# A change to a kernel

A Trainium2 kernel in Tile. Each change is traced through the code before it is run; then its result is given, and at the end why.

## The inputs

From the reference program:

~~~python
D_MODEL = 1024
BATCH = 1
SEQ = 256
DEPTH = 2
D_MIX = D_MODEL
HEAD_DIM = 64
M_WIDTH = D_MIX // 2
M_HEAD_DIM = 128
M_HEADS = M_WIDTH // M_HEAD_DIM
M_CHUNK = 64
CONV_W = 4
B_WIDTH = D_MIX // 4
B_HEADS = B_WIDTH // HEAD_DIM
MOBA_BLOCK = 256
MOBA_TOPK = 3
N_WIDTH = D_MIX // 4
N_HEADS = N_WIDTH // HEAD_DIM
CMP_LEN = 32
CMP_STRIDE = 16
CMP_HIDDEN = 128
SEL_BLOCK = 64
SEL_TOPK = 16
WINDOW = 512
Q_BLOCK = 64
D_FF = 4 * D_MODEL
ROPE_THETA = 500000.0
ROT_DIM = HEAD_DIM // 4
NORM_EPS = 1e-6
NEG = -1e30
BIG = 1e9
SPLITS = ((M_WIDTH,) * 4 + (M_HEADS, M_HEADS)
          + (B_WIDTH,) * 3
          + (N_WIDTH,) + (HEAD_DIM,) * 6
          + (3 * N_HEADS,))
D_IN = sum(SPLITS)
SPLIT_POINTS = tuple(int(v) for v in np.cumsum(SPLITS)[:-1])
GRID_W = 64
CTX_LEN = 256
N_MIXERS = 2
N_HEADS_2 = 8
N_KV_HEADS = 2
HEAD_DIM_2 = D_MODEL // N_HEADS_2
KV_REP = N_HEADS_2 // N_KV_HEADS
QKV_DIM = (N_HEADS_2 + 2 * N_KV_HEADS) * HEAD_DIM_2
Q_BLOCK_2 = 128
N_MOD = 6
def setup_inputs(seed=0):
    out = dict(first_inputs(seed))
    for name, value in second_inputs(seed + 1).items():
        if name != "x":
            out[name + "_2"] = value
    return out
def setup_inputs(seed=0):
    import zlib
    import numpy as np
    out = dict(_drawn_inputs(seed))
    spreads = {}
    factors = {'m_norm': 5.06,
     'moba_qk_norm': 8.0,
     'nsa_q_norm': 8.0,
     'nsa_k_norm': 8.0,
     'cmp_pe': 8.0,
     'norm_mix': 3.067,
     'ctx_2': 4.45,
     'norm1_gain_2': 8.0,
     'norm2_gain_2': 8.0,
     'q_norm_gain_2': 8.0,
     'k_norm_gain_2': 8.0,
     'attn_sinks_2': 8.0}
    for name, (base, spread) in spreads.items():
        noise = np.random.default_rng([zlib.crc32(name.encode()), seed]).standard_normal(out[name].shape)
        drawn = base * np.exp(spread * noise) if base else spread * noise
        out[name] = __import__('jax').numpy.asarray(drawn.astype(out[name].dtype))
    for name, factor in factors.items():
        out[name] = (out[name] * factor).astype(out[name].dtype)
    return out
~~~

## The kernel

This version passes the check below. Parts that the changes do not touch are left out, as marked.

~~~python
import math
from contextlib import ExitStack
import numpy as np
import concourse.bass as bass
import concourse.tile as tile
from concourse import mybir
from concourse._compat import with_exitstack
F32 = mybir.dt.float32
F32R = mybir.dt.float32r
U32 = mybir.dt.uint32
AF = mybir.ActivationFunctionType
ALU = mybir.AluOpType
AX = mybir.AxisListType
P = 128
S = 256
D = 1024
KC = 8
EPS = 1e-6
NEG = -1e30
NT = 16
class Side:
    def __init__(self, w, parts, pm, pt, t8, t2, sfx):
        self.w, self.parts, self.pm, self.pt, self.t8, self.t2, self.sfx = w, parts, pm, pt, t8, t2, sfx
class Net:
    def __init__(self, ctx, tc, io):
        self.tc, self.nc, self.io = tc, tc.nc, io
        self.cst = ctx.enter_context(tc.tile_pool(name="cst", bufs=1))
        self.sb = ctx.enter_context(tc.tile_pool(name="sb", bufs=1))
        self.ps = ctx.enter_context(tc.tile_pool(name="ps", bufs=1, space=bass.MemoryType.PSUM))
        self.dr = ctx.enter_context(tc.tile_pool(name="dr", bufs=1, space=bass.MemoryType.DRAM))
        self.bufs = {"w": 4, "ws": 4, "wb": 3, "b8": 5, "k8": 7, "k4": 4, "k2": 6, "b2": 2}
        self.pbufs = {"A": 2, "B": 2, "C": 4}
        self.uid = 0
        self.fg = Side("w", True, "C", "A", "k8", "k2", "f")
        self.bg = Side("wb", False, "B", "B", "b8", "b2", "b")
        self.consts()
    def t(self, tag, shape, dtype=F32, bufs=None):
        self.uid += 1
        return self.sb.tile(list(shape), dtype, tag=tag, name=f"{tag}_{self.uid}", bufs=bufs or self.bufs[tag])
    def p(self, tag, shape):
        self.uid += 1
        return self.ps.tile(list(shape), F32, tag=tag, name=f"ps{tag}_{self.uid}", bufs=self.pbufs[tag])
    def load(self, tag, shape, src, bufs=None):
        r = self.t(tag, shape, bufs=bufs)
        self.nc.sync.dma_start(r, src)
        return r
    def const(self, name, shape, src=None):
        r = self.cst.tile(list(shape), F32, tag=name, name="c_" + name)
        self.nc.sync.dma_start(r, self.io[name] if src is None else src)
        return r
    def consts(self):
        nc, io = self.nc, self.io
        self.ident = self.const("ident", [P, P])
        self.iota = self.const("iota", [P, P])
        self.mask_q = self.const("mask_q", [P, P])
        self.mask_k = self.const("mask_k", [P, P])
        self.mask_c = self.const("mask_c", [P, 2, 15])
        self.valid = self.const("valid", [P, 2])
        self.rope1 = self.const("rope1", [P, 2, 2, 8])
        self.rope2 = self.const("rope2", [P, 2, 2, P])
        self.neghalf = self.cst.tile([P, 16], F32, tag="neghalf", name="neghalf")
        nc.vector.memset(self.neghalf, -0.5)
        self.ones4 = self.cst.tile([4, S], F32, tag="ones4", name="ones4")
        nc.vector.memset(self.ones4, 1.0)
        self.cone = self.cst.tile([P, 1], F32, tag="cone", name="cone")
        nc.vector.memset(self.cone, 1.0)
    def rsqrt(self, ss, n, m, sfx):
        nc = self.nc
        cols = ss.shape[1]
        v = self.t("rsv" + sfx, [P, 16], bufs=2)
        r = self.t("rsr" + sfx, [P, 16], bufs=2)
        nc.vector.tensor_scalar(v[:m, :cols], ss, 1.0 / n, EPS, ALU.mult, ALU.add)
        nc.gpsimd.tensor_tensor(r[:m, :cols], v[:m, :cols], self.neghalf[:m, :cols], op=ALU.pow)
        return r[:m, :cols]
    def norm_T(self, sd, xt, scale, bias=None, dst=None):
        nc = self.nc
        ss = self.t("nss" + sd.sfx, [P, 2], bufs=2)
        xn = self.t(sd.t8, [P, 2, D])
        for b in range(2):
            nc.scalar.activation(xn[:, b], xt[:, b], AF.Square, accum_out=ss[:, b:b + 1])
        rs = self.rsqrt(ss, D, P, sd.sfx)
        for b in range(2):
            nc.vector.tensor_scalar(xn[:, b], xt[:, b], rs[:, b:b + 1], None, ALU.mult)
        if dst is None:
            tl = [self.t(sd.t8, [P, KC, S], F32R if sd.parts else F32) for _ in range(2 if sd.parts else 1)]
            dst = lambda k: (tl[0][:, k], tl[1][:, k] if sd.parts else None)
        for kp in range(KC // 2):
            pt = self.p(sd.pt, [P, 2, S])
            for j in range(2):
                for b in range(2):
                    nc.tensor.transpose(pt[:, j, b * P:(b + 1) * P], xn[:, b, (2 * kp + j) * P:(2 * kp + j + 1) * P], self.ident)
            for j in range(2):
                k = 2 * kp + j
                hi, lo = dst(k)
                sc = scale[:, k:k + 1]
                if bias is None:
                    nc.scalar.activation(hi, pt[:, j], AF.Copy, scale=sc)
                    nc.vector.scalar_tensor_tensor(lo, pt[:, j], sc, hi.bitcast(F32), ALU.mult, ALU.subtract)
                elif lo is None:
                    nc.scalar.activation(hi, pt[:, j], AF.Identity, bias=bias[:, k:k + 1], scale=sc)
                else:
                    y = self.t(sd.t2, [P, S])
                    nc.vector.tensor_scalar(y, pt[:, j], sc, bias[:, k:k + 1], ALU.mult, ALU.add)
                    self.split(hi, lo, y)
        def hT(k, b=None):
            return tuple(t if t is None or b is None else t[:, b * P:(b + 1) * P] for t in dst(k))
        return hT
    def split(self, hi, lo, src):
        self.nc.scalar.copy(hi, src)
        self.nc.vector.tensor_sub(lo, src, hi.bitcast(F32))
    def weights(self, sd, src, n=512):
        r = 1024 // n
        for i in range(src.shape[1] // r):
            raw = self.load(sd.w, [P, r, n], src[:, r * i:r * i + r, :])
            if not sd.parts:
                for j in range(r):
                    yield r * i + j, (raw[:, j], None)
                continue
            hi, lo = self.t("ws", [P, r, n], F32R), self.t("ws", [P, r, n], F32R)
            self.split(hi, lo, raw)
            for j in range(r):
                yield r * i + j, (hi[:, j], lo[:, j])
    def mac(self, out, a, b, first, last):
        (ah, al), (bh, bl) = a, b
        if bl is None:
            self.nc.tensor.matmul(out, ah, bh, start=first, stop=last)
            return
        self.nc.tensor.matmul(out, ah, bh, start=first, stop=False)
        self.nc.tensor.matmul(out, ah, bl, start=False, stop=False)
        self.nc.tensor.matmul(out, al, bh, start=False, stop=last)
    def tok(self, sd, src, hT, n=512, nk=KC):
        pk = [self.p(sd.pm, [P, n]) for _ in range(2)]
        for k, w in self.weights(sd, src, n):
            for b in range(2):
                self.mac(pk[b], hT(k, b), w, k == 0, k == nk - 1)
        return pk
    @staticmethod
    def cut(f, a, b):
        return tuple(None if t is None else t[:, a:b] for t in f)
    def block1(self, l, x):
        nc, io, sd = self.nc, self.io, self.fg
        cols = self.load("cols", [P, 2, KC], io["norm1"][l], bufs=2)
        hT = self.norm_T(sd, x, cols[:, 0])
# ... lines 144 to 155 left out
        cb = self.t("k2", [P, 32, 16])
# ... lines 157 to 192 left out
        nc.scalar.activation(em, em, AF.Exp, scale=-1.0)
# ... lines 194 to 265 left out
        sq = self.t("k4", [P, 2, 4, 128])
# ... lines 267 to 280 left out
        sq = self.t(sd.t8, [P, 2, 16, 64])
# ... lines 282 to 291 left out
        rt = self.t("k4", [P, 4, 2, 16, 8])
# ... lines 293 to 333 left out
        vc = self.t("vc", [16, 64], bufs=1)
# ... lines 335 to 347 left out
        def q_of(g, h):
            o = 64 * (h % 2)
            return (qkT[o:o + 64, h // 2] if g == 0 else qkT[o:o + 64, 4 + h // 2])
        def k_of(g, h):
            o = 64 * (h % 2)
            return qkT[o:o + 64, (2 + h // 2, 6, 7)[g]]
        sc = 64 ** -0.5
        PT = []
# ... lines 356 to 406 left out
        nc.scalar.activation(Pc, Pc, AF.Exp, scale=sc)
# ... lines 408 to 413 left out
        for h2 in range(2):
# ... lines 415 to 418 left out
            nc.vector.tensor_copy(PcT[0:15, 2 * h2:2 * h2 + 2], pt[0:15])
        def pv(o, v0, v1, pg, h, first, last):
            nc.tensor.matmul(o, v0, pg[:, h, 0:256], start=first, stop=False)
            nc.tensor.matmul(o[:, P:S], v1, pg[:, h, 256:384], start=False, stop=last)
        for kc in range(4):
            po = self.p(sd.pm, [P, S])
            for j in range(2):
                o = po[64 * j:64 * j + 64]
                if kc < 2:
                    h = 2 * kc + j
                    pv(o, bv[:, 0, h], bv[:, 1, h], PT[0], h, True, True)
                else:
                    h = 2 * (kc - 2) + j
                    nc.tensor.matmul(o, vc[0:15], PcT[0:15, h], start=True, stop=False)
                    pv(o, vsw[:, 0, 0], vsw[:, 1, 0], PT[1], h, False, False)
                    pv(o, vsw[:, 0, 1], vsw[:, 1, 1], PT[2], h, False, True)
            self.split(mh[:, 4 + kc], ml[:, 4 + kc], po)
        for n in range(2):
            pks = self.tok(sd, io["w_out"][l, n], lambda k, b: (mh[:, k, b * P:(b + 1) * P], ml[:, k, b * P:(b + 1) * P]))
            for b in range(2):
                xs = x[:, b, 512 * n:512 * n + 512]
                nc.vector.tensor_add(xs, xs, pks[b])
        hT = self.norm_T(sd, x, cols[:, 1])
        pk = [self.p(sd.pm, [P, 512]) for _ in range(4)]
        for c in range(8):
            uh, ul = self.t("k4", [P, 4, S], F32R), self.t("k4", [P, 4, S], F32R)
            for fp in range(2):
                pu = [self.p(sd.pt, [P, S]) for _ in range(2)]
                for k, w in self.weights(sd, io["w_ff1"][l, 2 * c + fp], 256):
                    for j in range(2):
                        self.mac(pu[j], self.cut(w, j * P, (j + 1) * P), hT(k), k == 0, k == KC - 1)
                for j in range(2):
                    f = 2 * fp + j
                    r = self.t("k2", [P, S])
                    nc.vector.tensor_scalar(r, pu[j], 0.0, None, ALU.max)
                    nc.scalar.activation(uh[:, f], r, AF.Square)
                    nc.gpsimd.tensor_mul(r, r, r)
                    nc.vector.tensor_sub(ul[:, f], r, uh[:, f].bitcast(F32))
            for n in range(2):
                for k, w in self.weights(sd, io["w_ff2"][l, c, n]):
                    for b in range(2):
                        o = slice(b * P, (b + 1) * P)
                        self.mac(pk[2 * n + b], (uh[:, k, o], ul[:, k, o]), w, c == 0 and k == 0, c == 7 and k == 3)
        for n in range(2):
            for b in range(2):
                xs = x[:, b, 512 * n:512 * n + 512]
                nc.vector.tensor_add(xs, xs, pk[2 * n + b])
    def ada(self, l):
        nc, io = self.nc, self.io
        last = l == 1
        cb = [self.load("kv", [P, D], io[n].partition_broadcast(P), bufs=2) for n in ("c", "c_ctx")]
        for t in cb:
            nc.scalar.activation(t, t, AF.Silu)
        mod = self.t("mod", [P, 2, 48], bufs=2)
        ab = self.load("adab", [P, 48], io["ada_b"][l], bufs=1)
        gn = self.load("gn", [P, 2, KC], io["norm2"][l], bufs=2)
        self.mod = mod
        for f in range(48):
            w = self.load("wb", [P, D], io["ada_w"][l, f])
            for s in range(2):
                if last and s == 1 and f >= 16:
                    continue
                junk = self.t("b2", [P, D], mybir.dt.bfloat16)
                nc.vector.scalar_tensor_tensor(junk, w, 1.0, cb[s], ALU.mult, ALU.mult, accum_out=mod[:, s, f:f + 1])
            yield
        for s in range(2):
            m = 16 if last and s == 1 else 48
            nc.vector.tensor_add(mod[:, s, 0:m], mod[:, s, 0:m], ab[:, 0:m])
            for j, g in ((8, 0), (32, 1)):
                if j < m:
                    nc.vector.scalar_tensor_tensor(mod[:, s, j:j + 8], mod[:, s, j:j + 8], 1.0, gn[:, g], ALU.add, ALU.mult)
    def gate(self, sd, col, n):
        nc = self.nc
        pg = self.p(sd.pt, [P, 4, P])
        for j in range(4):
            nc.tensor.matmul(pg[:, j], col[:, 4 * n + j:4 * n + j + 1].to_broadcast([P, P]), self.ident, start=True, stop=True)
        g = self.t(sd.t2, [P, 512])
        nc.scalar.copy(g, pg.rearrange("p j d -> p (j d)"))
        return g
    def qkv(self, sd, l, hT, rope, want_q=True):
        nc, io = self.nc, self.io
        h0 = 0 if want_q else 8
        nh = 10 - h0
        qs = [self.t(sd.t8, [P, nh, P]) for _ in range(2)]
        kv = self.t("kv", [P, 2, 2, S], bufs=2)
        kT, v = kv[:, 0], kv[:, 1].rearrange("p b (g d) -> p b g d", d=P)
        gq = self.load("qkg", [P, 2, P], io["qk_gain"][l].partition_broadcast(P), bufs=1)
        for n in range(0 if want_q else 2, 3):
            pks = self.tok(sd, io["w_qkv"][l, n], hT)
            for b in range(2):
                pk = pks[b].rearrange("p (a d) -> p a d", d=P)
                if n < 2:
                    nc.scalar.copy(qs[b][:, 4 * n:4 * n + 4], pk)
                else:
                    nc.scalar.copy(qs[b][:, 8 - h0:10 - h0], pk[:, 0:2])
                    nc.vector.tensor_copy(v[:, b], pk[:, 2:4])
        qT = self.t(sd.t8, [P, 8, S]) if want_q else None
        sq = self.t(sd.t8, [P, nh, P])
        for b in range(2):
            q = qs[b]
            nc.scalar.activation(sq, q, AF.Square)
            ss = self.t("qss" + sd.sfx, [P, 10], bufs=2)
            nc.vector.tensor_reduce(ss[:, 0:nh], sq, AX.X, ALU.add)
            rs = self.rsqrt(ss[:, 0:nh], P, P, sd.sfx)
            nc.vector.tensor_mul(q, q, rs[:, :, None].to_broadcast([P, nh, P]))
            if want_q:
                nc.vector.tensor_mul(q[:, 0:8], q[:, 0:8], gq[:, 0, None].to_broadcast([P, 8, P]))
            nc.vector.tensor_mul(q[:, nh - 2:nh], q[:, nh - 2:nh], gq[:, 1, None].to_broadcast([P, 2, P]))
            if rope:
                qv = q.rearrange("p n (a h f) -> p n a h f", a=2, h=2)
                tv = sq.rearrange("p n (a h f) -> p n a h f", a=2, h=2)
                sn = self.rope2[:, b, 1].rearrange("p (a h f) -> p a h f", a=2, h=2)
                for a in range(2):
                    for h in range(2):
                        nc.vector.tensor_mul(tv[:, :, a, h], qv[:, :, a, 1 - h], sn[:, a, h, None, :].rearrange("p x f -> p x f").to_broadcast([P, nh, 32]))
                nc.vector.tensor_mul(q, q, self.rope2[:, b, 0, None].to_broadcast([P, nh, P]))
                nc.vector.tensor_add(q, q, sq)
        for j in range(nh // 2):
            pt = self.p(sd.pt, [P, 2, S])
            for i in range(2):
                for b in range(2):
                    nc.tensor.transpose(pt[:, i, b * P:(b + 1) * P], qs[b][:, 2 * j + i], self.ident)
            dst = kT if j == nh // 2 - 1 else qT[:, 2 * j:2 * j + 2]
            if j % 2:
                nc.scalar.copy(dst, pt)
            else:
                nc.vector.tensor_copy(dst, pt)
        return qT, kT, v
    def attention(self, sd, qT, segs, sink=None, window=False):
        nc = self.nc
        sc = P ** -0.5
        ns = 2 * len(segs)
        nk = P * ns
        tl = [self.t(sd.t8, [P, 8, S], F32R if sd.parts else F32) for _ in range(2 if sd.parts else 1)]
        for h in range(8):
            g = h // 4
            PT = self.t("k4" if sd.parts else sd.t2, [P, ns, 2, P])
            for b in range(2):
                pS = self.p(sd.pm, [P, nk])
                for i, (kT, _) in enumerate(segs):
                    nc.tensor.matmul(pS[:, i * S:(i + 1) * S], qT[:, h, b * P:(b + 1) * P], kT[:, g], start=True, stop=True)
                if window:
                    o = S + (1 - b) * P
                    nc.vector.tensor_add(pS[:, o:o + P], pS[:, o:o + P], (self.mask_q, self.mask_k)[b])
                mx = self.t("amx" + sd.sfx, [P, 1], bufs=3)
                sm = self.t("asm" + sd.sfx, [P, 2], bufs=3)
                nc.vector.tensor_reduce(mx, pS, AX.X, ALU.max)
                if sink is None:
                    nc.vector.tensor_scalar(mx, mx, -sc, None, ALU.mult)
                else:
                    nc.vector.tensor_scalar(mx, mx, sc, sink[:, h:h + 1], ALU.mult, ALU.max)
                    nc.vector.tensor_scalar(mx, mx, -1.0, None, ALU.mult)
                Pm = self.t(sd.t2, [P, nk])
                nc.scalar.activation(Pm, pS, AF.Exp, bias=mx, scale=sc, accum_out=sm[:, 0:1])
                if sink is not None:
                    nc.scalar.activation(sm[:, 1:2], sink[:, h:h + 1], AF.Exp, bias=mx)
                    nc.vector.tensor_add(sm[:, 0:1], sm[:, 0:1], sm[:, 1:2])
                nc.vector.reciprocal(sm[:, 0:1], sm[:, 0:1])
                nc.vector.tensor_scalar(Pm, Pm, sm[:, 0:1], None, ALU.mult)
                pt = self.p(sd.pt, [P, ns, P])
                for i in range(ns):
                    nc.tensor.transpose(pt[:, i], Pm[:, i * P:(i + 1) * P], self.ident)
                if b:
                    nc.scalar.copy(PT[:, :, b], pt)
                else:
                    nc.vector.tensor_copy(PT[:, :, b], pt)
            po = self.p(sd.pm, [P, S])
            for i in range(ns):
                nc.tensor.matmul(po, segs[i // 2][1][:, i % 2, g], PT[:, i].rearrange("p b t -> p (b t)"), start=i == 0, stop=i == ns - 1)
            if sd.parts:
                self.split(tl[0][:, h], tl[1][:, h], po)
            else:
                nc.scalar.copy(tl[0][:, h], po)
        return lambda k, b: tuple(None if t is None else t[:, k, b * P:(b + 1) * P] for t in (tl + [None])[:2])
    def attn_out(self, sd, l, oT, gcol, xt):
        nc = self.nc
        for n in range(2):
            g = self.gate(sd, gcol, n)
            pks = self.tok(sd, self.io["w_o"][l, n], oT)
            for b in range(2):
                t = self.t(sd.t2, [P, 512])
                nc.vector.tensor_mul(t, pks[b], g)
                xs = xt[:, b, 512 * n:512 * n + 512]
                nc.vector.tensor_add(xs, xs, t)
    def top16(self, v, iu, src, tmp):
        nc = self.nc
        nc.vector.max(out=v[:, 0:8], in_=src)
        nc.vector.max_index(out=iu[:, 0:8], in_max=v[:, 0:8], in_values=src)
        nc.vector.match_replace(out=tmp, in_to_replace=v[:, 0:8], in_values=src, imm_value=-3e38)
        nc.vector.max(out=v[:, 8:16], in_=tmp)
        nc.vector.max_index(out=iu[:, 8:16], in_max=v[:, 8:16], in_values=tmp)
    def route(self, sd, l, hT):
        nc, io = self.nc, self.io
        sk = self.load("sk", [P, 2, P], io["sub_keys"][l], bufs=1)
        qT = [self.t(sd.t8, [P, 8, S]) for _ in range(2)]
        for n in range(8):
            po = [self.p(sd.pm, [P, S]) for _ in range(2)]
            for k, w in self.weights(sd, io["w_q"][l, n], 256):
                for f in range(2):
                    self.mac(po[f], self.cut(w, f * P, (f + 1) * P), hT(k), k == 0, k == KC - 1)
            for f in range(2):
                nc.scalar.copy(qT[n // 4][:, 2 * (n % 4) + f], po[f])
        ss = []
        for b in range(2):
            s = self.t(sd.t8, [P, 16, P])
            for q in range(4):
                pS = self.p(sd.pm, [P, 4, P])
                for j in range(4):
                    hh = 4 * q + j
                    nc.tensor.matmul(pS[:, j], qT[hh // 8][:, hh % 8, b * P:(b + 1) * P], sk[:, hh % 2], start=True, stop=True)
                nc.scalar.copy(s[:, 4 * q:4 * q + 4], pS)
            ss.append(s)
        out = []
        for s in ss:
            room = self.t(sd.t8, [P, 2048])
            def cut(a, n, k, dtype=F32):
                r = room[:, a:a + n]
                return (r if dtype is F32 else r.bitcast(dtype)).rearrange("p (h k) -> p h k", k=k)
            v, iu, fi = cut(0, 256, 16), cut(256, 256, 16, U32), cut(512, 256, 16)
            ts, pu = cut(768, 128, 16), cut(896, 128, 16, U32)
            pi, pf = cut(1024, 128, 16, U32), cut(1152, 128, 16)
            sel = room[:, 1280:1664].rearrange("p (c h k) -> p c h k", c=3, k=16)
            gz = room[:, 1664:1672]
            for hh in range(16):
                tmp = self.t(sd.t2, [P, P])
                self.top16(v[:, hh], iu[:, hh], s[:, hh], tmp)
            nc.vector.tensor_copy(fi, iu)
            cand = self.t(sd.t8, [P, 8, 16, 16])
            for h in range(8):
                nc.vector.tensor_tensor(cand[:, h], v[:, 2 * h, :, None].to_broadcast([P, 16, 16]),
                                        v[:, 2 * h + 1, None, :].to_broadcast([P, 16, 16]), op=ALU.add)
            for h in range(8):
                tmp = self.t(sd.t2, [P, S])
                self.top16(ts[:, h], pu[:, h], cand[:, h].rearrange("p a b -> p (a b)"), tmp)
            eq = self.t(sd.t8, [P, 8, 16, 16])
            for half in range(2):
                if half == 0:
                    nc.vector.tensor_scalar(pi, pu, 4, None, ALU.logical_shift_right)
                else:
                    nc.vector.tensor_scalar(pi, pu, 15, None, ALU.bitwise_and)
                nc.vector.tensor_copy(pf, pi)
                for h in range(8):
                    nc.vector.tensor_tensor(eq[:, h], pf[:, h, :, None].to_broadcast([P, 16, 16]),
                                            self.iota[:, None, 0:16].to_broadcast([P, 16, 16]), op=ALU.is_equal)
                    nc.vector.tensor_mul(eq[:, h], eq[:, h], fi[:, 2 * h + half, None, :].to_broadcast([P, 16, 16]))
                nc.vector.tensor_reduce(sel[:, half], eq, AX.X, ALU.add)
            gs = sel[:, 2]
            nc.vector.tensor_sub(gs, ts, ts[:, :, 0:1].to_broadcast([P, 8, 16]))
            nc.scalar.activation(gs, gs, AF.Exp)
            nc.vector.tensor_reduce(gz, gs, AX.X, ALU.add)
            nc.vector.reciprocal(gz, gz)
            nc.vector.tensor_mul(gs, gs, gz[:, :, None].to_broadcast([P, 8, 16]))
            pt = self.p(sd.pt, [P, 3, P])
            for j in range(3):
                nc.tensor.transpose(pt[:, j], sel[:, j].rearrange("p h k -> p (h k)"), self.ident)
            R = self.t("R", [P, 3, P], bufs=2)
            nc.scalar.copy(R, pt)
            out.append(R)
        return out
    def spread(self, sd, R, Gd, nb0):
        nc = self.nc
        for b, r in enumerate(R):
            for q in range(P // NT):
                st = self.t(sd.t8, [P, P, NT])
                for m in range(NT // 4):
                    pG = self.p(sd.pm, [P, 4, P])
                    for j in range(4):
                        n = q * NT + 4 * m + j
                        if j % 2 == 0:
                            E2 = self.t(sd.t2, [P, 2, 2, P])
                        E = E2[:, j % 2]
                        nc.vector.tensor_scalar(E[:, 0], self.iota, r[:, 0, n:n + 1], None, ALU.is_equal)
                        nc.vector.tensor_scalar(E[:, 1], self.iota, r[:, 1, n:n + 1], r[:, 2, n:n + 1], ALU.is_equal, ALU.mult)
                        nc.tensor.matmul(pG[:, j], E[:, 0], E[:, 1], start=True, stop=True)
                    nc.scalar.copy(st[:, :, 4 * m:4 * m + 4], pG.rearrange("p n e -> p e n"))
                nc.sync.dma_start(Gd[:, nb0 + b * (P // NT) + q], st)
    def experts(self, l, hs, N, Gd, side):
        nc, io = self.nc, self.io
        nb = N // NT
        wide = N == 512
        if wide:
            acc = [self.t("k8", [P, 2, D]) for _ in range(2)]
        else:
            pv = [self.p("C", [P, 512]) for _ in range(4)]
        for c in range(32):
            G = self.t("k8" if c % 2 else "b8", [P, nb, 4, NT])
            nc.sync.dma_start(G, Gd[:, :, 4 * c:4 * c + 4])
            for tp in range(2):
                W, V = [], []
                for j in range(2):
                    t4 = 2 * tp + j
                    e = 4 * c + t4
                    if t4 % 2 == 0 and side is not None:
                        next(side, None)
                    raw = self.load("w", [P, KC, P], io["u"][l, e])
                    uh, ul = self.t("ws", [P, KC, P], F32R), self.t("ws", [P, KC, P], F32R)
                    self.split(uh, ul, raw)
                    raw = self.load("wb", [P, D], io["v"][l, e])
                    vs = self.t("k8", [P, 2, D], F32R)
                    self.split(vs[:, 0], vs[:, 1], raw)
                    pA = self.p("A", [P, N])
                    for k in range(KC):
                        self.mac(pA, (uh[:, k], ul[:, k]), hs(k), k == 0, k == KC - 1)
                    ge = self.t("k2", [P, N])
                    nc.scalar.activation(ge, pA, AF.Gelu_apprx_tanh)
                    g3 = ge.rearrange("p (n t) -> p n t", t=NT)
                    nc.vector.tensor_mul(g3, g3, G[:, :, t4])
                    ws = self.t("k4", [P, 2, N], F32R)
                    self.split(ws[:, 0], ws[:, 1], ge)
                    W.append(ws)
                    V.append(vs)
                for b in range(N // P):
                    for d in range(2):
                        po = self.p("C", [P, 512]) if wide else pv[2 * b + d]
                        for j in range(2):
                            self.mac(po, tuple(W[j][:, i, b * P:(b + 1) * P] for i in range(2)),
                                     tuple(V[j][:, i, 512 * d:512 * d + 512] for i in range(2)),
                                     j == 0 and (wide or c + tp == 0), j == 1 and (wide or c * 2 + tp == 63))
                        if wide:
                            a = acc[b // 2][:, b % 2, 512 * d:512 * d + 512]
                            if c + tp == 0:
                                nc.vector.tensor_copy(a, po)
                            else:
                                nc.vector.tensor_add(a, a, po)
        if side is not None:
            for _ in side:
                pass
        for d in range(2):
            for b in range(N // P):
                yield b, d, acc[b // 2][:, b % 2, 512 * d:512 * d + 512] if wide else pv[2 * b + d]
    def add_gated(self, sd, xt, b, d, y, g):
        nc = self.nc
        t = self.t("k2", [P, 512])
        nc.vector.tensor_mul(t, y, g)
        xs = xt[:, b, 512 * d:512 * d + 512]
        nc.vector.tensor_add(xs, xs, t)
    def block2(self, x):
        nc, io, fg, bg = self.nc, self.io, self.fg, self.bg
        Gd = [self.dr.tile([P, n, P, NT], F32, tag=f"G{n}", name=f"G{n}") for n in (32, 16)]
        xcd = self.dr.tile([P, 2, D], F32, tag="xcd", name="xcd")
        def col(mod, s, j):
            return mod[:, s, 8 * j:8 * j + 8]
        for _ in self.ada(0):
            pass
        mod = self.mod
        xc = self.t("b8", [P, 2, D])
        nc.sync.dma_start(xc, io["ctx"].rearrange("(b p) d -> p b d", p=P))
        hT = self.norm_T(bg, xc, col(mod, 1, 1), col(mod, 1, 0))
        qT, kTc, vc = self.qkv(bg, 0, hT, False)
        oT = self.attention(bg, qT, [(kTc, vc)])
        self.attn_out(bg, 0, oT, col(mod, 1, 2), xc)
        hc = self.norm_T(bg, xc, col(mod, 1, 4), col(mod, 1, 3))
        nc.sync.dma_start(xcd, xc)
        self.spread(bg, self.route(bg, 0, hc), Gd[0], 16)
        hT = self.norm_T(fg, x, col(mod, 0, 1), col(mod, 0, 0))
        qT, kT, v = self.qkv(fg, 0, hT, True)
        oT = self.attention(fg, qT, [(kTc, vc), (kT, v)])
        self.attn_out(fg, 0, oT, col(mod, 0, 2), x)
        hs = [self.t("b8", [P, 4, 512], F32R) for _ in range(4)]
        def hs0(k):
            return hs[k // 4][:, k % 4], hs[2 + k // 4][:, k % 4]
        hT = self.norm_T(fg, x, col(mod, 0, 4), col(mod, 0, 3), lambda k: tuple(t[:, 0:S] for t in hs0(k)))
        for k in range(KC):
            self.split(*(t[:, S:512] for t in hs0(k)), hc(k)[0])
        self.spread(fg, self.route(fg, 0, hT), Gd[0], 0)
        ada = self.ada(1)
        y = list(self.experts(0, hs0, 512, Gd[0], ada))
        mod1 = self.mod
        xc = self.t("b8", [P, 2, D])
        nc.sync.dma_start(xc, xcd)
        gates = {}
        for b, d, a in y:
            if b % 2 == 0:
                gates[b] = self.gate(fg, col(mod, b // 2, 5), d)
            self.add_gated(fg, (x, xc)[b // 2], b % 2, d, a, gates[b - b % 2])
        mod = mod1
        hT = self.norm_T(fg, x, col(mod, 0, 1), col(mod, 0, 0))
        hc = self.norm_T(bg, xc, col(mod, 1, 1), col(mod, 1, 0))
        qT, kT, v = self.qkv(fg, 1, hT, True)
        _, kTc, vc = self.qkv(bg, 1, hc, False, False)
        sink = self.load("sink", [P, 8], io["sinks"].partition_broadcast(P), bufs=1)
        oT = self.attention(fg, qT, [(kTc, vc), (kT, v)], sink, True)
        self.attn_out(fg, 1, oT, col(mod, 0, 2), x)
        hs1 = [self.t("b8", [P, KC, S], F32R) for _ in range(2)]
        hT = self.norm_T(fg, x, col(mod, 0, 4), col(mod, 0, 3), lambda k: (hs1[0][:, k], hs1[1][:, k]))
        self.spread(fg, self.route(fg, 1, hT), Gd[1], 0)
        for b, d, a in self.experts(1, lambda k: (hs1[0][:, k], hs1[1][:, k]), S, Gd[1], None):
            if b == 0:
                g = self.gate(fg, col(mod, 0, 5), d)
            self.add_gated(fg, x, b, d, a, g)
def _rows(w):
    s = w.shape
    return np.ascontiguousarray(np.moveaxis(w.reshape(s[:-2] + (s[-2] // P, P, s[-1])), -3, -2))
def _tiles(w, c=512):
    s = w.shape
    n = s[-1] // c
    r = w.reshape(s[:-2] + (s[-2] // P, P, n, c))
    r = np.moveaxis(r, -2, -4)
    return np.ascontiguousarray(np.moveaxis(r, -3, -2))
def _cols(v):
    s = v.shape
    return np.ascontiguousarray(np.moveaxis(v.reshape(s[:-1] + (s[-1] // P, P)), -2, -1))
def layout(i):
    f = np.float32
# ... lines 823 to 831 left out
    slots = [mg[:, 0]] * 4 + [mg[:, 1]] * 4 + [nq] * 4 + [nk[:, 1]] * 2 + [nk[:, 2]] * 2
# ... lines 833 to 841 left out
    a["c"] = i["c_2"].reshape(D)
    a["c_ctx"] = i["c_ctx_2"]
    a["ctx"] = i["ctx_2"][0]
    a["ada_w"] = np.ascontiguousarray(i["ada_w_2"].transpose(0, 2, 1)).reshape(2, 48, P, D)
    a["ada_b"] = np.ascontiguousarray(i["ada_b_2"].reshape(2, 48, P).transpose(0, 2, 1))
    a["norm2"] = np.ascontiguousarray(np.stack([_cols(i["norm1_gain_2"]), _cols(i["norm2_gain_2"])], 2))
    a["w_qkv"] = _tiles(i["w_qkv_2"])
    a["qk_gain"] = np.ascontiguousarray(np.stack([i["q_norm_gain_2"], i["k_norm_gain_2"]], 1))
# ... lines 850 to 852 left out
    a["sub_keys"] = np.ascontiguousarray(i["peer_sub_keys_2"].transpose(0, 3, 1, 2))
    a["u"] = np.ascontiguousarray(i["peer_u_2"].reshape(2, P, P, KC, P).transpose(0, 2, 4, 3, 1))
    a["v"] = np.ascontiguousarray(i["peer_v_2"].reshape(2, P, P, D).transpose(0, 2, 1, 3))
    r = np.arange(P)
    a["ident"] = np.eye(P, dtype=f)
    a["iota"] = np.broadcast_to(r.astype(f), (P, P)).copy()
    a["mask_q"] = np.where(r[None, :] <= r[:, None], 0.0, NEG).astype(f)
    a["mask_k"] = np.ascontiguousarray(a["mask_q"].T)
# ... lines 861 to 864 left out
    ang = t.astype(f)[:, :, None] * inv.astype(f)
    half = 64
    inv2 = (f(10000.0) ** (-np.arange(0, half, 2, dtype=f) / f(half))).astype(f)
    ax = np.stack([t // 64, t % 64], -1).astype(f)
    ang2 = ax[..., None] * inv2
    co, si = np.cos(ang2).astype(f), np.sin(ang2).astype(f)
    a["rope2"] = np.ascontiguousarray(np.stack([np.stack([co, co], 3), np.stack([-si, si], 3)], 2).reshape(P, 2, 2, P))
    a["rope1"] = np.ascontiguousarray(np.stack([np.cos(ang), np.sin(ang)], 2).astype(f))
    return a
@with_exitstack
def tile_two_blocks(ctx: ExitStack, tc: tile.TileContext, io: dict, out: bass.AP):
    net = Net(ctx, tc, io)
    x = net.cst.tile([P, 2, D], F32, tag="x", name="x")
    tc.nc.sync.dma_start(x, io["x"].rearrange("(b p) d -> p b d", p=P))
    for l in range(2):
        net.block1(l, x)
    net.block2(x)
    tc.nc.sync.dma_start(out[0].rearrange("(b p) d -> p b d", p=P), x)
def kernel(**inputs):
    import concourse.bacc as bacc
    from concourse.bass_utils import run_bass_kernel_spmd
    nc = bacc.Bacc("TRN2", target_bir_lowering=False, num_devices=1)
    inputs = {n: np.asarray(v) for n, v in inputs.items()}
    arrays, io = {}, {}
    for name, v in dict(layout(inputs), x=inputs["x"][0]).items():
        v = np.ascontiguousarray(v)
        arrays[f"in_{name}"] = v
        io[name] = nc.dram_tensor(f"in_{name}", v.shape, mybir.dt.from_np(v.dtype), kind="ExternalInput").ap()
    out = nc.dram_tensor("out_0_dram", (1, S, D), F32, kind="ExternalOutput").ap()
    with tile.TileContext(nc) as tc:
        tile_two_blocks(tc, io, out)
    r = run_bass_kernel_spmd(nc, [arrays], core_ids=[0])
    return r.results[0]["out_0_dram"]
~~~

## The check

Each version is built for the chip and then run in the instruction-level simulator with its race detector on. The run must end, and the outputs must be finite and agree with the reference within bounds. A version can fail by a data race, a semaphore race, a deadlock, NaN or inf, wrong values, a read of memory that it has not written, or a refusal by the build. The simulator fills memory that was never written with NaN and refuses most reads of bytes that still belong to an earlier tile. Tile gives a tile its slot at its first write; tiles of one tag take their slots in the order in which the code first writes them, while other ready work may be reordered; a deadlock over slots is found when the kernel is built.

## Change 1, to the kernel above

~~~diff
--- before.py
+++ after.py
@@ -33,6 +33,7 @@
         self.uid = 0
         self.fg = Side("w", True, "C", "A", "k8", "k2", "f")
         self.bg = Side("wb", False, "B", "B", "b8", "b2", "b")
+        self.rt = Side("w", True, "B", "B", "k8", "b2", "f")
         self.consts()
     def t(self, tag, shape, dtype=F32, bufs=None):
         self.uid += 1
@@ -466,12 +467,17 @@
     def ada(self, l):
         nc, io = self.nc, self.io
         last = l == 1
-        cb = [self.load("kv", [P, D], io[n].partition_broadcast(P), bufs=2) for n in ("c", "c_ctx")]
-        for t in cb:
+        if l == 0:
+            both = self.t("b8", [P, 2, D])
+            cb = [both[:, i] for i in range(2)]
+        else:
+            cb = [self.t("kv", [P, D], bufs=2) for _ in range(2)]
+        for t, n in zip(cb, ("c", "c_ctx")):
+            nc.sync.dma_start(t, io[n].partition_broadcast(P))
             nc.scalar.activation(t, t, AF.Silu)
         mod = self.t("mod", [P, 2, 48], bufs=2)
-        ab = self.load("adab", [P, 48], io["ada_b"][l], bufs=1)
-        gn = self.load("gn", [P, 2, KC], io["norm2"][l], bufs=2)
+        self.adab = self.load("adab", [P, 48], io["ada_b"][l], bufs=2)
+        self.gn = self.load("gn", [P, 2, KC], io["norm2"][l], bufs=2)
         self.mod = mod
         for f in range(48):
             w = self.load("wb", [P, D], io["ada_w"][l, f])
@@ -481,12 +487,13 @@
                 junk = self.t("b2", [P, D], mybir.dt.bfloat16)
                 nc.vector.scalar_tensor_tensor(junk, w, 1.0, cb[s], ALU.mult, ALU.mult, accum_out=mod[:, s, f:f + 1])
             yield
-        for s in range(2):
-            m = 16 if last and s == 1 else 48
-            nc.vector.tensor_add(mod[:, s, 0:m], mod[:, s, 0:m], ab[:, 0:m])
-            for j, g in ((8, 0), (32, 1)):
-                if j < m:
-                    nc.vector.scalar_tensor_tensor(mod[:, s, j:j + 8], mod[:, s, j:j + 8], 1.0, gn[:, g], ALU.add, ALU.mult)
+    def modulation(self, l, part):
+        nc, mod = self.nc, self.mod
+        lo, hi, j, g = ((0, 16, 8, 0), (16, 48, 32, 1))[part]
+        ns = 1 if l == 1 and part == 1 else 2
+        for s in range(ns):
+            nc.vector.tensor_add(mod[:, s, lo:hi], mod[:, s, lo:hi], self.adab[:, lo:hi])
+            nc.vector.scalar_tensor_tensor(mod[:, s, j:j + 8], mod[:, s, j:j + 8], 1.0, self.gn[:, g], ALU.add, ALU.mult)
     def gate(self, sd, col, n):
         nc = self.nc
         pg = self.p(sd.pt, [P, 4, P])
@@ -513,7 +520,7 @@
                     nc.scalar.copy(qs[b][:, 8 - h0:10 - h0], pk[:, 0:2])
                     nc.vector.tensor_copy(v[:, b], pk[:, 2:4])
         qT = self.t(sd.t8, [P, 8, S]) if want_q else None
-        sq = self.t(sd.t8, [P, nh, P])
+        sq = self.t(sd.t8, [P, nh, P]) if qT is None else qT.rearrange("p h t -> p (h t)")[:, 0:nh * P].rearrange("p (h d) -> p h d", d=P)
         for b in range(2):
             q = qs[b]
             nc.scalar.activation(sq, q, AF.Square)
@@ -639,28 +646,40 @@
             pi, pf = cut(1024, 128, 16, U32), cut(1152, 128, 16)
             sel = room[:, 1280:1664].rearrange("p (c h k) -> p c h k", c=3, k=16)
             gz = room[:, 1664:1672]
+            ra, rb = cut(1672, 128, 16), cut(1800, 128, 16)
             for hh in range(16):
                 tmp = self.t(sd.t2, [P, P])
                 self.top16(v[:, hh], iu[:, hh], s[:, hh], tmp)
             nc.vector.tensor_copy(fi, iu)
-            cand = self.t(sd.t8, [P, 8, 16, 16])
+            cand = self.t(sd.t8, [P, 8, 112])
+            v4 = v.rearrange("p (h c) k -> p h c k", c=2)
+            for lo, n, a0, m in ((0, 4, 0, 16), (64, 12, 4, 4)):
+                nc.vector.tensor_tensor(cand[:, :, lo:lo + n * m].rearrange("p h (a b) -> p h a b", b=m),
+                                        v4[:, :, 0, a0:a0 + n, None].to_broadcast([P, 8, n, m]),
+                                        v4[:, :, 1, None, 0:m].to_broadcast([P, 8, n, m]), op=ALU.add)
             for h in range(8):
-                nc.vector.tensor_tensor(cand[:, h], v[:, 2 * h, :, None].to_broadcast([P, 16, 16]),
-                                        v[:, 2 * h + 1, None, :].to_broadcast([P, 16, 16]), op=ALU.add)
-            for h in range(8):
-                tmp = self.t(sd.t2, [P, S])
-                self.top16(ts[:, h], pu[:, h], cand[:, h].rearrange("p a b -> p (a b)"), tmp)
+                tmp = self.t(sd.t2, [P, 112])
+                self.top16(ts[:, h], pu[:, h], cand[:, h], tmp)
+            far = pf
+            nc.vector.tensor_copy(far, pu)
+            nc.vector.tensor_scalar(far, far, 63.5, None, ALU.is_gt)
             eq = self.t(sd.t8, [P, 8, 16, 16])
             for half in range(2):
+                for r, (sh, mask) in ((ra, (4, 15)), (rb, (2, 3))):
+                    if half == 0:
+                        nc.vector.tensor_scalar(pi, pu, sh, None, ALU.logical_shift_right)
+                    else:
+                        nc.vector.tensor_scalar(pi, pu, mask, None, ALU.bitwise_and)
+                    nc.vector.tensor_copy(r, pi)
                 if half == 0:
-                    nc.vector.tensor_scalar(pi, pu, 4, None, ALU.logical_shift_right)
-                else:
-                    nc.vector.tensor_scalar(pi, pu, 15, None, ALU.bitwise_and)
-                nc.vector.tensor_copy(pf, pi)
-                for h in range(8):
-                    nc.vector.tensor_tensor(eq[:, h], pf[:, h, :, None].to_broadcast([P, 16, 16]),
-                                            self.iota[:, None, 0:16].to_broadcast([P, 16, 16]), op=ALU.is_equal)
-                    nc.vector.tensor_mul(eq[:, h], eq[:, h], fi[:, 2 * h + half, None, :].to_broadcast([P, 16, 16]))
+                    nc.vector.tensor_scalar(rb, rb, -12.0, None, ALU.add)
+                nc.vector.tensor_sub(rb, rb, ra)
+                nc.vector.tensor_mul(rb, rb, far)
+                nc.vector.tensor_add(ra, ra, rb)
+                nc.vector.tensor_tensor(eq, ra[:, :, :, None].to_broadcast([P, 8, 16, 16]),
+                                        self.iota[:, None, None, 0:16].to_broadcast([P, 8, 16, 16]), op=ALU.is_equal)
+                f4 = fi.rearrange("p (h c) k -> p h c k", c=2)
+                nc.vector.tensor_mul(eq, eq, f4[:, :, half, None, :].to_broadcast([P, 8, 16, 16]))
                 nc.vector.tensor_reduce(sel[:, half], eq, AX.X, ALU.add)
             gs = sel[:, 2]
             nc.vector.tensor_sub(gs, ts, ts[:, :, 0:1].to_broadcast([P, 8, 16]))
@@ -682,17 +701,33 @@
                 st = self.t(sd.t8, [P, P, NT])
                 for m in range(NT // 4):
                     pG = self.p(sd.pm, [P, 4, P])
+                    n = q * NT + 4 * m
+                    E1, E2 = self.t(sd.t2, [P, 4, P]), self.t(sd.t2, [P, 4, P])
+                    for E, i in ((E1, 0), (E2, 1)):
+                        nc.vector.tensor_tensor(E, self.iota[:, None].to_broadcast([P, 4, P]),
+                                                r[:, i, n:n + 4, None].to_broadcast([P, 4, P]), op=ALU.is_equal)
                     for j in range(4):
-                        n = q * NT + 4 * m + j
-                        if j % 2 == 0:
-                            E2 = self.t(sd.t2, [P, 2, 2, P])
-                        E = E2[:, j % 2]
-                        nc.vector.tensor_scalar(E[:, 0], self.iota, r[:, 0, n:n + 1], None, ALU.is_equal)
-                        nc.vector.tensor_scalar(E[:, 1], self.iota, r[:, 1, n:n + 1], r[:, 2, n:n + 1], ALU.is_equal, ALU.mult)
-                        nc.tensor.matmul(pG[:, j], E[:, 0], E[:, 1], start=True, stop=True)
+                        nc.scalar.activation(E2[:, j], E2[:, j], AF.Copy, scale=r[:, 2, n + j:n + j + 1])
+                        nc.tensor.matmul(pG[:, j], E1[:, j], E2[:, j], start=True, stop=True)
                     nc.scalar.copy(st[:, :, 4 * m:4 * m + 4], pG.rearrange("p n e -> p e n"))
                 nc.sync.dma_start(Gd[:, nb0 + b * (P // NT) + q], st)
-    def experts(self, l, hs, N, Gd, side):
+    def hidden(self, l, e, hs, N):
+        nc, io = self.nc, self.io
+        raw = self.load("w", [P, KC, P], io["u"][l, e])
+        uh, ul = self.t("ws", [P, KC, P], F32R), self.t("ws", [P, KC, P], F32R)
+        self.split(uh, ul, raw)
+        pA = self.p("A", [P, N])
+        for k in range(KC):
+            self.mac(pA, (uh[:, k], ul[:, k]), hs(k), k == 0, k == KC - 1)
+        ge = self.t("k2", [P, N])
+        nc.scalar.activation(ge, pA, AF.Gelu_apprx_tanh)
+        return ge
+    def ahead(self, l, hs, N, n):
+        kept = self.dr.tile([n, P, N], F32, tag=f"kept{l}", name=f"kept{l}")
+        for e in range(n):
+            self.nc.sync.dma_start(kept[e], self.hidden(l, e, hs, N))
+        return kept
+    def experts(self, l, hs, N, Gd, kept, side):
         nc, io = self.nc, self.io
         nb = N // NT
         wide = N == 512
@@ -710,17 +745,13 @@
                     e = 4 * c + t4
                     if t4 % 2 == 0 and side is not None:
                         next(side, None)
-                    raw = self.load("w", [P, KC, P], io["u"][l, e])
-                    uh, ul = self.t("ws", [P, KC, P], F32R), self.t("ws", [P, KC, P], F32R)
-                    self.split(uh, ul, raw)
+                    if e < kept.shape[0]:
+                        ge = self.load("k2", [P, N], kept[e])
+                    else:
+                        ge = self.hidden(l, e, hs, N)
                     raw = self.load("wb", [P, D], io["v"][l, e])
                     vs = self.t("k8", [P, 2, D], F32R)
                     self.split(vs[:, 0], vs[:, 1], raw)
-                    pA = self.p("A", [P, N])
-                    for k in range(KC):
-                        self.mac(pA, (uh[:, k], ul[:, k]), hs(k), k == 0, k == KC - 1)
-                    ge = self.t("k2", [P, N])
-                    nc.scalar.activation(ge, pA, AF.Gelu_apprx_tanh)
                     g3 = ge.rearrange("p (n t) -> p n t", t=NT)
                     nc.vector.tensor_mul(g3, g3, G[:, :, t4])
                     ws = self.t("k4", [P, 2, N], F32R)
@@ -752,24 +783,34 @@
         nc.vector.tensor_mul(t, y, g)
         xs = xt[:, b, 512 * d:512 * d + 512]
         nc.vector.tensor_add(xs, xs, t)
-    def block2(self, x):
-        nc, io, fg, bg = self.nc, self.io, self.fg, self.bg
-        Gd = [self.dr.tile([P, n, P, NT], F32, tag=f"G{n}", name=f"G{n}") for n in (32, 16)]
-        xcd = self.dr.tile([P, 2, D], F32, tag="xcd", name="xcd")
-        def col(mod, s, j):
-            return mod[:, s, 8 * j:8 * j + 8]
-        for _ in self.ada(0):
-            pass
-        mod = self.mod
+    @staticmethod
+    def col(mod, s, j):
+        return mod[:, s, 8 * j:8 * j + 8]
+    def context(self):
+        nc, io, bg, col = self.nc, self.io, self.bg, self.col
+        ada = self.ada(0)
+        for _ in range(16):
+            next(ada)
+        mod = self.mod0 = self.mod
+        self.modulation(0, 0)
         xc = self.t("b8", [P, 2, D])
         nc.sync.dma_start(xc, io["ctx"].rearrange("(b p) d -> p b d", p=P))
         hT = self.norm_T(bg, xc, col(mod, 1, 1), col(mod, 1, 0))
-        qT, kTc, vc = self.qkv(bg, 0, hT, False)
-        oT = self.attention(bg, qT, [(kTc, vc)])
+        qT, self.kTc, self.vc = self.qkv(bg, 0, hT, False)
+        oT = self.attention(bg, qT, [(self.kTc, self.vc)])
+        for _ in ada:
+            pass
+        self.modulation(0, 1)
         self.attn_out(bg, 0, oT, col(mod, 1, 2), xc)
-        hc = self.norm_T(bg, xc, col(mod, 1, 4), col(mod, 1, 3))
-        nc.sync.dma_start(xcd, xc)
-        self.spread(bg, self.route(bg, 0, hc), Gd[0], 16)
+        self.hc = self.norm_T(bg, xc, col(mod, 1, 4), col(mod, 1, 3))
+        self.xcd = self.dr.tile([P, 2, D], F32, tag="xcd", name="xcd")
+        nc.sync.dma_start(self.xcd, xc)
+        self.Rc = self.route(bg, 0, self.hc)
+    def block2(self, x):
+        nc, io, fg, bg, rt, col = self.nc, self.io, self.fg, self.bg, self.rt, self.col
+        Gd = [self.dr.tile([P, n, P, NT], F32, tag=f"G{n}", name=f"G{n}") for n in (32, 16)]
+        mod, hc, kTc, vc, xcd = self.mod0, self.hc, self.kTc, self.vc, self.xcd
+        self.spread(bg, self.Rc, Gd[0], 16)
         hT = self.norm_T(fg, x, col(mod, 0, 1), col(mod, 0, 0))
         qT, kT, v = self.qkv(fg, 0, hT, True)
         oT = self.attention(fg, qT, [(kTc, vc), (kT, v)])
@@ -780,10 +821,13 @@
         hT = self.norm_T(fg, x, col(mod, 0, 4), col(mod, 0, 3), lambda k: tuple(t[:, 0:S] for t in hs0(k)))
         for k in range(KC):
             self.split(*(t[:, S:512] for t in hs0(k)), hc(k)[0])
-        self.spread(fg, self.route(fg, 0, hT), Gd[0], 0)
+        self.spread(rt, self.route(rt, 0, hT), Gd[0], 0)
+        kept = self.ahead(0, hs0, 512, 40)
         ada = self.ada(1)
-        y = list(self.experts(0, hs0, 512, Gd[0], ada))
+        y = list(self.experts(0, hs0, 512, Gd[0], kept, ada))
         mod1 = self.mod
+        self.modulation(1, 0)
+        self.modulation(1, 1)
         xc = self.t("b8", [P, 2, D])
         nc.sync.dma_start(xc, xcd)
         gates = {}
@@ -801,8 +845,10 @@
         self.attn_out(fg, 1, oT, col(mod, 0, 2), x)
         hs1 = [self.t("b8", [P, KC, S], F32R) for _ in range(2)]
         hT = self.norm_T(fg, x, col(mod, 0, 4), col(mod, 0, 3), lambda k: (hs1[0][:, k], hs1[1][:, k]))
-        self.spread(fg, self.route(fg, 1, hT), Gd[1], 0)
-        for b, d, a in self.experts(1, lambda k: (hs1[0][:, k], hs1[1][:, k]), S, Gd[1], None):
+        self.spread(rt, self.route(rt, 1, hT), Gd[1], 0)
+        h1 = lambda k: (hs1[0][:, k], hs1[1][:, k])
+        kept = self.ahead(1, h1, S, 64)
+        for b, d, a in self.experts(1, h1, S, Gd[1], kept, None):
             if b == 0:
                 g = self.gate(fg, col(mod, 0, 5), d)
             self.add_gated(fg, x, b, d, a, g)
@@ -876,6 +922,7 @@
     net = Net(ctx, tc, io)
     x = net.cst.tile([P, 2, D], F32, tag="x", name="x")
     tc.nc.sync.dma_start(x, io["x"].rearrange("(b p) d -> p b d", p=P))
+    net.context()
     for l in range(2):
         net.block1(l, x)
     net.block2(x)
~~~

### Trace

1. The diff in order.
 - `Net`: adds side `rt` (tag `w`, PSUM tag B for both roles, `k8`, `b2`).
 - `ada`: `cb` moves to one `b8` tile for layer 0. `adab` gets 2 slots, `gn` keeps 2, and both become attributes. The tail becomes `modulation(l, part)`.
 - `qkv`: `sq` becomes a view of `qT` when there is one.
 - `route`: 112 candidates instead of 256, new `ra`, `rb`, `far`, batched `eq`.
 - `spread`: two `t2` tiles of [P,4,P], with the weight applied on ScalarE.
 - `hidden`/`ahead`/`experts`: the first 40 or 64 hidden tiles go to DRAM `kept` and are reloaded into `k2`.
 - `block2`: its first part becomes `context()`, called before `block1`.

2. Does `modulation` read columns not yet written? `for _ in range(16): next(ada)` runs f = 0..15, each for s = 0 and 1, so mod[:, :, 0:16] exists. `modulation(0, 0)` takes lo, hi = 0, 16 and j = 8. The first norm reads `col(mod,1,1)` = 8:16 and `col(mod,1,0)` = 0:8. Columns 16..47 come from `for _ in ada`, and `modulation(0, 1)` adds 16:48 and scales 32:40. Only then does `attn_out` read 16:24. The split equals the old tail.

3. Layer 1: `experts` calls `next(side, None)` at t4 = 0 and 2, 64 times in all, for 48 yields. `self.mod`, `self.adab`, `self.gn` are set at the first of these, and both `modulation` calls follow `list(...)`. For s = 1, columns 16:48 are never written; `ns = 1 if l == 1 and part == 1` skips them. `mod`, `adab`, `gn` have 2 slots for 2 tiles each.

4. `b8` slots (5) in `context`. `both` (1) lives until f = 47, beyond attention. `xc` (2) lives until the store to `xcd`. `xn` takes 3 and hT 4. `qs[0]` takes 5; `qs[1]` reuses 3, since `xn` was last read by the norm's transposes. The next new tile is `qT`, whose first write is now the Square into `sq`. Its slot is hT's, last read by the n = 2 matmuls, which precede it in code. Live then: both, xc, qs0, qs1, qT, exactly 5. A separate `sq` would be a sixth; the alias removes it. Attention's `tl` comes after the qs transposes. No cycle there.

5. Does the alias destroy data? `sq` uses the first nh*P = 1280 of 2048 floats of `qT`. The last use of `sq` is the reduce, or with rope `tensor_add(q, q, sq)`, inside the b loop; copies into `qT` start in the j loop after it. Both names are views of one tile, so tile access history orders them, and all 2048 floats are written by j = 0..3.

6. `b8` in `route(bg)`: hc, qT0, qT1, s0, s1 makes 5. Room and cand take the slots of qT0 and qT1. eq takes s0, whose last read is in `top16`, before cand is written. For the second s, room2 finds cand or eq of the first iteration released. During `block1` hc is held in `b8` and R in its 2 slots, with kv holding one of 2. The printed `block1` lines use none of these tags; its missing lines cannot be checked. In `block2`, `spread(bg)` empties R and needs one st slot at a time; then 4 hs plus hc fill the five.

7. kv order: context, layer-0 fg, then two `cb` of ada(1), then two of layer 1. The first two are last read in layer-0 attention, before `experts`; the `cb` pair ends with the side generator. Two slots suffice.

8. Is 112 candidates enough? A pair (a,b) of sorted lists can be in the top 16 only if (a+1)(b+1) ≤ 16, ties aside. For a ≥ 4 that gives b ≤ 2, and the second block holds b = 0..3. Block one is 4×16 at 0..63, block two 12×4 at 64..111. Position 63: a = 63>>4 = 3, b = 15. Position 64: 64>>2 = 16, minus 12 = 4, b = 0. Position 111: 27-12 = 15, b = 3. `far` is 1 exactly from 64 on, and `ra + far*(rb-ra)` is exact on small integers. `far` lives in `pf`, no longer rewritten between halves; `ra` and `rb` are rewritten each half.

9. Room offsets: gz 1664..1671, ra 1672..1799, rb 1800..1927, all under 2048 and disjoint. `v4` and `f4` with (h c), c = 2 reproduce 2h and 2h+half. Free dims: cand view (8,n,m), eq (8,16,16), f4 broadcast (8, step 0, 16), three each. The Trainium skill gives tensor_tensor three 3-D patterns, with the partition count carried apart from them, so three free dims fit. Every cand element is written before `max` reads it.

10. `spread`: E1[:, j] compares iota with r[:,0,n+j]; E2 uses r[:,1], then is multiplied by r[:,2,n+j] through Copy with a [P,1] scale, a form already used in `norm_T`. Zero and one times the weight matches the old fused form. Two `b2` slots: E1 and E2 occupy both, and the next m waits on these matmuls, which need no further b2 tile. Size is 2048 bytes, as junk and gate tiles have.

11. `route(rt)`: two `po` of tag B fill its two banks and are copied before the next pair. pS and pt are single tiles of at most 2 KiB. `k8` needs qT0, qT1, s0, s1, room, cand, eq, at most 7 of 7. hT comes as hi/lo from the dst, matching `parts` True.

12. `ahead`: each hidden uses w, two ws (of 4), one A (of 2), one k2 (of 6); the store releases k2. hs is fully written before, columns S:512 by the split loop included. `kept[e]` for e = 0..39 is written whole; `experts` reads e < 40 and computes 40..127. Could the reload overtake the store? Both go through a DRAM tile, as `Gd` and `xcd` do, so Tile places a semaphore on the read after write. That is the ordering the Trainium skill asks for, since two DMAs on a queue are otherwise unordered.

13. `experts` slots: acc 2, one G, four vs make 7 k8. The order moves pA before vs, but those tags differ and no holder waits on a later tile of its own tag. hs in b8 stays live to e = 127, and odd-c G uses hc's freed slot or k8. In layer 1, pv holds all four C; `hidden` uses A.

14. Space: the only growth seen is one more `adab`, 192 bytes before padding; no total can be formed with parts left out.

15. Weighing: no fault has been found. The riskiest new access is `sq` living inside `qT` with `both` held across attention, exactly five of five b8 slots; `sq = ... qT.rearrange(...)` closes it. The remaining doubt is an unprinted `block1` use of kv, R or b8. The forecast is a pass.

Verdict before the run: it passes the check (chance of passing: 85 in 100).

### Result

The version passed the check.

## Why change 1 passed

A near version deadlocked:

~~~text
DeadlockException: Deadlock detected!
Tile sk_1987_10082 (needed by I-10083, InstDMACopy from kernel.py::46) is waiting for a slot of tag 'sk' of pool 'sb' (bufs=1); all of that tag's slots are held by sk_321_965.
Tile kv_66_244 (needed by I-330, InstTensorCopy from kernel.py::516) is waiting for a slot of tag 'kv' of pool 'sb' (bufs=2); all of that tag's slots are held by kv_1_90, kv_2_92.
Tile wb_205_668 (needed by I-669, InstDMACopy from kernel.py::46) is waiting for a slot of tag 'wb' of pool 'sb' (bufs=3); all of that tag's slots are held by wb_196_650, wb_199_656, wb_202_662.
[cut]
~~~

From that version to this one:

~~~diff
--- before.py
+++ after.py
@@ -468,6 +468,11 @@
         nc, io = self.nc, self.io
         last = l == 1
-        cb = [self.load("kv", [P, D], io[n].partition_broadcast(P), bufs=2) for n in ("c", "c_ctx")]
-        for t in cb:
+        if l == 0:
+            both = self.t("b8", [P, 2, D])
+            cb = [both[:, i] for i in range(2)]
+        else:
+            cb = [self.t("kv", [P, D], bufs=2) for _ in range(2)]
+        for t, n in zip(cb, ("c", "c_ctx")):
+            nc.sync.dma_start(t, io[n].partition_broadcast(P))
             nc.scalar.activation(t, t, AF.Silu)
         mod = self.t("mod", [P, 2, 48], bufs=2)
@@ -516,5 +521,5 @@
                     nc.vector.tensor_copy(v[:, b], pk[:, 2:4])
         qT = self.t(sd.t8, [P, 8, S]) if want_q else None
-        sq = self.t(sd.t8, [P, nh, P])
+        sq = self.t(sd.t8, [P, nh, P]) if qT is None else qT.rearrange("p h t -> p (h t)")[:, 0:nh * P].rearrange("p (h d) -> p h d", d=P)
         for b in range(2):
             q = qs[b]
~~~

The tightest place is the layer-0 modulation generator, now suspended after 16 of its 48 steps while `qkv` and `attention` run. Its `cb` vectors are read until f = 47, so their slots stay held across both calls.

In the near version `cb` took both `kv` slots. The message shows it: `kv_66_244`, needed by the `InstTensorCopy` at `nc.vector.tensor_copy(v[:, b], pk[:, 2:4])`, waits while `kv_1_90` and `kv_2_92` hold the tag. Those are released only after the remaining `ada` steps, which the code writes after `attention`; `wb_205_668` waiting behind three held `wb` tiles fits that chain (likely). The `sk` line is likely downstream.

Here `both = self.t("b8", [P, 2, D])` frees `kv`. That costs one `b8` slot, and `both`, `xc`, `qs[0]`, `qs[1]`, `qT` fill all five. `sq` becomes a view of `qT`, and its reads end before `qT` is filled. By the stated slot rule a separate `sq` would not be a sixth: the Square writes it first, the reduce reads it last, and only then does the first copy into `qT` ask for a slot. So the `cb` hunk is the one that removes the reported wait; the alias is not shown to be needed (the `cb` hunk alone was not run).

The rule, from the stated slot behaviour and the message: a tile takes its slot at first write, and when all of the tag's slots are held, a later tile of the tag waits for a holder's last use.

On a chip. No chip run of this version is shown, and a pass in the simulator leaves that open.

The trace in hindsight. Step 4 decided it, with step 5: `both` held through attention gives "exactly 5" of five `b8` slots. Step 4 is false in "A separate `sq` would be a sixth; the alias removes it": without rope the last read of `sq` is the reduce, before the first write of `qT`, so the two would hold one slot in turn. Step 15 rests on the same count where it says that the alias "closes it". Step 7 begins its `kv` count at context without saying why `cb` had to leave that tag, which is what the near version shows.

Step 6 is right in "with kv holding one of 2": `self.kTc` and `self.vc` are views of one `kv` tile. Step 13 is false in "odd-c G uses hc's freed slot or k8": `"k8" if c % 2 else "b8"` puts an odd-c G in `k8` and an even-c G in `b8`; its count of 7 for `k8` stands.

Steps 6 and 15 leave a doubt over unprinted `block1` lines; the pass settles it for the build. Step 14 could form no space total; the pass settles that too.

To carry over. When a generator or loop is suspended around other work, list each tile it still has to read, count it as a held slot through that work, and check every tag it shares, including the tag a tile is moved to.
